# A change to a kernel

A Trainium2 kernel in Tile. Each change is traced through the code before it is run; then its result is given, and at the end why.

## The inputs

From the reference program:

~~~python
D_MODEL = 1024
BATCH = 1
SEQ = 128
DEPTH = 2
DEC_BATCH = 1
DEC_SEQ = 1024
PAST_LEN = 128
GRID_W = 64
D_FF = 4 * D_MODEL
EPS = 1e-6
D_RNN = D_MODEL // 2
RNN_BLOCKS = 8
RNN_BLOCK = D_RNN // RNN_BLOCKS
CONV_W = 4
LRU_C = 8.0
D_POOL = D_MODEL // 2
POOL_WINDOWS = (2, 4, 8, 16)
POOL_GROUP = D_POOL // len(POOL_WINDOWS)
N_HEADS = 16
QK_NOPE = 64
QK_ROPE = 32
V_HEAD = 64
Q_RANK = 384
KV_RANK = 256
ROPE_BASE = 10000.0
Q_BLOCK = 128
kernel_name = "hybrid_rglru_pool_mla_dit_step"
~~~

The reference program's inputs, by name, type and shape:

~~~text
x_prompt: float32 [1, 128, 1024]
x_sample: float32 [1, 1024, 1024]
state_l0_lru: float32 [1, 2, 512]
cache_l1_ckv: float32 [1, 128, 256]
cache_l1_kpe: float32 [1, 128, 32]
c: float32 [1, 1024]
c_ctx: float32 [1024]
l0_w_mod: float32 [1024, 6144]
l0_b_mod: float32 [6144]
l0_g_mix: float32 [1024]
l0_g_ffn: float32 [1024]
l0_w_in: float32 [1024, 1536]
l0_conv_w: float32 [4, 512]
l0_conv_b: float32 [512]
l0_lru_w_a: float32 [2, 8, 64, 64]
l0_lru_b_a: float32 [2, 512]
l0_lru_w_i: float32 [2, 8, 64, 64]
l0_lru_b_i: float32 [2, 512]
l0_lru_lam: float32 [2, 512]
l0_pool_w: float32 [4, 128, 128]
l0_pool_scale: float32 [512]
l0_w_out: float32 [1024, 1024]
l0_ffn_w1: float32 [1024, 4096]
l0_ffn_w2: float32 [4096, 1024]
l1_w_mod: float32 [1024, 6144]
l1_b_mod: float32 [6144]
l1_g_mix: float32 [1024]
l1_g_ffn: float32 [1024]
l1_w_in: float32 [1024, 672]
l1_g_q: float32 [384]
l1_w_qb: float32 [384, 1536]
l1_g_kv: float32 [256]
l1_w_kvb: float32 [256, 2048]
l1_w_out: float32 [1024, 1024]
l1_ffn_w1: float32 [1024, 4096]
l1_ffn_w2: float32 [4096, 1024]
g_final: float32 [1024]
~~~

## The kernel

This version passes the check below.

~~~python
import numpy as np
import concourse.bass as bass
import concourse.tile as tile
from concourse import mybir
from concourse.masks import make_identity
F32 = mybir.dt.float32
F32R = mybir.dt.float32r
AF = mybir.ActivationFunctionType
OP = mybir.AluOpType
AX = mybir.AxisListType
PSUM = bass.MemoryType.PSUM
DRAM = bass.MemoryType.DRAM
_E = mybir.EngineType
MANUAL = {_E.PE, _E.DVE}
P = 128
D = 1024
KT = D // P
NS = 1024
NP = 128
T = NS + NP
CH = 384
NC = T // CH
SPLIT = NS - 2 * CH
GAP = 8
TL = T + GAP
POFF = NS + GAP
LCH = [(0, 384), (384, 384), (768, 392)]
PADW = TL + 16
NK = T + NP
DFF = 4096
EPS = 1e-6
HEADS = 16
QR = 384
KVR = 256
SCALE = 96.0 ** -0.5
WINDOWS = (2, 4, 8, 16)
V_BMOD = [0, 48]
V_GMIX = [96, 112]
V_GFFN = [104, 120]
V_GFIN = 128
V_CW = 136
V_CB = 152
V_BA = 156
V_BI = 164
V_LAM = 172
V_PS = 180
V_H0 = 184
V_GQ = 192
V_GKV = 195
V_N = 200
SB, TB, GB, OB = 3, 3, 1, 1
ORDER = {"pe": "Q0 Q1 Q2 T0 T1 T2 P F", "act": "Y X H0 H1 E0 E1 E2 H2", "ve": "Y X M0 M1 M2 B L0 L1 L2"}
def body(tc, A, O):
    with tc.manual_schedule(engines={mybir.EngineType.PE}):
        emit(tc, A, O)
def emit(tc, A, O):
    nc = tc.nc
    act = nc.scalar.activation
    ve = nc.vector
    po = nc.gpsimd
    mm = nc.tensor.matmul
    def pool(name, bufs=1, side="left", space=None):
        kw = dict(name=name, bufs=bufs, reuse_waits="tile")
        if space is not None:
            kw["space"] = space
        if space != DRAM:
            kw["side"] = side
        else:
            kw.pop("reuse_waits")
        return tc.tile_pool(**kw)
    class Scope:
        def __init__(self, *a, **k):
            self.cm = pool(*a, **k)
            self.p = self.cm.__enter__()
            self.n = a[0]
            self.i = 0
        def t(self, shape, dt=F32, tag=None, bufs=None):
            self.i += 1
            nm = f"{self.n}_{tag or 't'}_{self.i}"
            kw = dict(name=nm)
            kw["tag"] = tag or nm
            if bufs is not None:
                kw["bufs"] = bufs
            return self.p.tile(list(shape), dt, **kw)
        def close(self):
            self.cm.__exit__(None, None, None)
    cs = Scope("const")
    dr = Scope("dram", space=DRAM)
    wp = Scope("w")
    state = dict(ps=Scope("ps", space=PSUM), wl=Scope("wl"))
    def bank():
        return state["ps"].t([P, 512], tag="b", bufs=8)
    cond = cs.t([P, KT, 2])
    nc.sync.dma_start(cond, A["cond"])
    vec = cs.t([P, V_N])
    nc.sync.dma_start(vec, A["vecs"])
    ident = cs.t([P, P])
    make_identity(nc, ident)
    ones = cs.t([P, P])
    ve.memset(ones, 1.0)
    epst = cs.t([P, 1])
    ve.memset(epst, EPS)
    edge = cs.t([P, 4, 16])
    gq = cs.t([P, 3])
    ve.tensor_scalar(gq, vec[:, V_GQ:V_GQ + 3], SCALE, None, op0=OP.mult)
    sil = cs.t([P, KT, 2])
    act(sil, cond, AF.Silu)
    mod = [cs.t([P, 48, 2]) for _ in range(2)]
    sc_mix = [cs.t([P, KT, 2]) for _ in range(2)]
    sc_ffn = [cs.t([P, KT, 2]) for _ in range(2)]
    def split(hi, lo, src, eng=ve):
        if eng is None:
            po.tensor_scalar(hi, src, 1.0, 0.0, op0=OP.mult, op1=OP.add)
            eng = po
        else:
            act(hi, src, AF.Copy)
        eng.tensor_tensor(lo, src, hi.bitcast(F32), op=OP.subtract)
    def mm3(out, wh, wl, hh, hl, start, stop):
        mm(out, wh, hh, start=start, stop=False)
        mm(out, wh, hl, start=False, stop=False)
        mm(out, wl, hh, start=False, stop=stop)
    def load(src, cols=1024, scope=None):
        raw = (scope or wp).t([P, 1024], tag="raw", bufs=8 if scope else 3)
        nc.sync.dma_start(raw[:, :cols], src)
        return raw[:, :cols]
    def parts(raw, scope=None, tag="hl", bufs=3, eng=ve):
        s = scope or state["wl"]
        cols = raw.shape[-1]
        h = s.t([P, cols], F32R, tag=tag + "h", bufs=bufs)
        l = s.t([P, cols], F32R, tag=tag + "l", bufs=bufs)
        split(h, l, raw, eng=eng)
        return h, l
    def unit(src, cols=1024, scope=None, tag="hl", bufs=3):
        return parts(load(src, cols), scope, tag, bufs)
    def mod_scale(l, which):
        o, g0, f0 = ((sc_mix, V_GMIX, 8), (sc_ffn, V_GFFN, 32))[which]
        g = vec[:, g0[l]:g0[l] + KT].unsqueeze(2).to_broadcast([P, KT, 2])
        ve.scalar_tensor_tensor(o[l], mod[l][:, f0:f0 + KT, :], 1.0, g, op0=OP.add, op1=OP.mult)
    def mod_steps(l, r, scope=None):
        pm = bank()
        ve.memset(pm, 0.0)
        for k in range(KT):
            raw = load(A[f"w_mod{l}"][k * P:(k + 1) * P, r * 1024:(r + 1) * 1024], scope=scope)
            for hf in range(2):
                g = 32 * (2 * (k % 2) + hf)
                mm(pm[g:g + 2, :], sil[:, k, :], raw[:, hf * 512:(hf + 1) * 512],
                   start=k < 2, stop=k >= KT - 2, tile_position=(0, g))
            yield
        row = (scope or wp).t([P, 512], tag="raw", bufs=8 if scope else 3)
        act(row, pm, AF.Copy)
        tp = bank()
        for b in range(4):
            nc.tensor.transpose(tp[:, b * P:(b + 1) * P], row[:, b * P:(b + 1) * P], ident)
        tv = tp.rearrange("p (b g s) -> p g b s", g=4, s=32)
        dst = mod[l][:, r * 8:(r + 1) * 8, :].rearrange("p (h b) q -> p h b q", h=2)
        bm = vec[:, V_BMOD[l] + r * 8:V_BMOD[l] + (r + 1) * 8].rearrange("p (h b) -> p h b", h=2)
        ve.tensor_tensor(dst, tv[:, 0:2, :, 0:2], bm.unsqueeze(3).to_broadcast([P, 2, 4, 2]), op=OP.add)
        ve.tensor_tensor(dst, tv[:, 2:4, :, 0:2], dst, op=OP.add)
        if r in (1, 4):
            mod_scale(l, r // 4)
        yield
    def mod_slow(l, r, s):
        acc = [s.t([P, CH], tag="acc", bufs=2) for _ in range(2)]
        for k in range(KT):
            raw = s.t([P, CH], tag="sq", bufs=2)
            nc.sync.dma_start(raw, A[f"w_mod{l}"][k * P:(k + 1) * P, r * CH:(r + 1) * CH])
            for q in range(2):
                if k == 0:
                    ve.tensor_scalar(acc[q], raw, sil[:, k, q:q + 1], None, op0=OP.mult)
                else:
                    ve.scalar_tensor_tensor(acc[q], raw, sil[:, k, q:q + 1], acc[q], op0=OP.mult, op1=OP.add)
        pm = bank()
        ve.memset(pm, 0.0)
        yield
        for q in range(2):
            mm(pm[32 * q:32 * q + 2, :CH], ones[:, 0:2], acc[q], start=True, stop=True, tile_position=(0, 32 * q))
        row = s.t([P, CH], tag="rs", bufs=2)
        act(row, pm[:, :CH], AF.Copy)
        yield
        tp = bank()
        for b in range(3):
            nc.tensor.transpose(tp[:, b * P:(b + 1) * P], row[:, b * P:(b + 1) * P], ident)
        tv = tp[:, :CH].rearrange("p (b g s) -> p b g s", g=4, s=32)
        bm = vec[:, V_BMOD[l] + r * 3:V_BMOD[l] + (r + 1) * 3]
        ve.tensor_tensor(mod[l][:, r * 3:(r + 1) * 3, :], tv[:, :, 0:2, 0], bm.unsqueeze(2).to_broadcast([P, 3, 2]),
                         op=OP.add)
    def run(*gens):
        for g in gens:
            for _ in g:
                pass
    def groups(c):
        if c < NC - 1:
            return [(0, CH, 0)]
        return [(0, SPLIT, 0), (SPLIT, CH, 1)]
    class Norm:
        def __init__(self, n, scope):
            self.n, self.s = n, scope
            self.acc, self.rs = {}, {}
        def square(self, c, x, eng=po, acc=None):
            if c not in self.acc:
                self.acc[c] = self.s.t([P, CH], tag="acc", bufs=2) if acc is None else acc
                act(self.acc[c], x, AF.Square)
            else:
                q = self.s.t([P, CH], tag="sq", bufs=2)
                act(q, x, AF.Square)
                eng.tensor_tensor(self.acc[c], self.acc[c], q, op=OP.add)
        def stat(self, c, then=None, inplace=False):
            yield 2.5
            a = self.acc.pop(c)
            b = bank()
            for j in range(CH // P):
                mm(b[:, j:j + 1], a[:, j * P:(j + 1) * P], ones[:, 0:1], start=True, stop=True)
            col = cs.t([P, 4], tag="col", bufs=2)[:, :CH // P]
            act(col, b[:, :CH // P], AF.Sqrt, bias=epst, scale=1.0 / self.n)
            ve.reciprocal(col, col)
            for j in range(CH // P):
                ve.tensor_scalar(a[:, j * P:(j + 1) * P], ident, col[:, j:j + 1], None, op0=OP.mult)
            yield 1.8
            b = bank()
            for j in range(CH // P):
                mm(b[:, j * P:(j + 1) * P], ones, a[:, j * P:(j + 1) * P], start=True, stop=True)
            self.rs[c] = a if inplace else self.s.t([P, CH], tag="rs", bufs=2)
            act(self.rs[c], b[:, :CH], AF.Copy)
            if then:
                then(c)
    def modulate(norm, x, c, hs, l, ffn, lo_eng=(po, ve), inplace=False):
        scl = (sc_ffn if ffn else sc_mix)[l]
        sh0 = 24 if ffn else 0
        hh, hl = hs[c]
        for k in range(KT):
            xn = x[c][:, k, :]
            if not inplace:
                xn = norm.s.t([P, CH], tag="xn", bufs=2)
                ve.tensor_tensor(xn, x[c][:, k, :], norm.rs[c], op=OP.mult)
            for a, b, g in groups(c):
                ve.tensor_scalar(xn[:, a:b], xn[:, a:b], scl[:, k, g:g + 1],
                                 mod[l][:, sh0 + k, g:g + 1], op0=OP.mult, op1=OP.add)
            split(hh[:, k, :], hl[:, k, :], xn, eng=lo_eng[k % len(lo_eng)])
    ahead = []
    def tick(us):
        for g in list(ahead):
            g[1] -= us
            if g[1] <= 0:
                g[1] = next(g[0], None)
                if g[1] is None:
                    ahead.remove(g)
    def begin(g):
        ahead.append([g, next(g)])
    class Tail:
        def __init__(self, norm, x, apply=None):
            self.norm, self.x, self.apply, self.due = norm, x, apply, []
        def after(self, c, m):
            self.norm.square(c, self.x[c][:, m, :])
            if m == KT - 1:
                begin(self.norm.stat(c, self.ready))
        def ready(self, c):
            if self.apply:
                self.apply(c)
            else:
                self.due.append(c)
    def accum(x, b, m, c, gate, gap=0):
        for a, e, g in groups(c):
            o = gap if g else 0
            xv = x[c][:, m, a:e]
            ve.scalar_tensor_tensor(xv, b[:, a + o:e + o], gate[:, m, g:g + 1], xv, op0=OP.mult, op1=OP.add)
    def project(u, hs, c):
        b = bank()
        wh, wl = u
        hh, hl = hs[c]
        for k in range(KT):
            mm3(b[:, :CH], wh[:, k * P:(k + 1) * P], wl[:, k * P:(k + 1) * P], hh[:, k, :], hl[:, k, :],
                k == 0, k == KT - 1)
        tick(3.9)
        return b
    def chunk_pairs(s, n):
        return [(s.t([P, KT, CH], F32R), s.t([P, KT, CH], F32R)) for _ in range(n)]
    ht = Scope("ht")
    hs = chunk_pairs(ht, NC)
    sg = Scope("gslot", side="right")
    gslot = lambda: sg.t([P, PADW], tag="g", bufs=4)
    ns = Scope("n0", side="right")
    xin = [ns.t([P, KT, CH]) for _ in range(NC)]
    nm = Norm(D, ns)
    def first_norm(c):
        for k in range(KT):
            nm.square(c, xin[c][:, k, :], eng=(ve, po)[k % 2])
        yield from nm.stat(c)
        for k in range(KT):
            ve.tensor_tensor(xin[c][:, k, :], xin[c][:, k, :], nm.rs[c], op=OP.mult)
    w0 = lambda m: unit(A["w_in0"][m])
    lam = vec[:, V_LAM:V_LAM + 8]
    kap = cs.t([P, 8])
    kap2 = cs.t([P, 8])
    lst = cs.t([P, 8])
    tl = cs.t([P, 4, 8])
    l0, l1, l2, l3 = (tl[:, j, :] for j in range(4))
    def decay():
        act(l0, lam, AF.Abs)
        act(l1, l0, AF.Tanh, scale=1.0 / 16)
        ve.tensor_scalar(l2, l1, 1.0, None, op0=OP.add)
        ve.reciprocal(l3, l2)
        ve.tensor_scalar(l2, l1, -1.0, 1.0, op0=OP.mult, op1=OP.add)
        ve.tensor_tensor(l0, l2, l3, op=OP.mult)
        for _ in range(3):
            ve.tensor_tensor(l0, l0, l0, op=OP.mult)
        ve.tensor_scalar(l1, l0, 2.0, None, op0=OP.add)
        ve.reciprocal(l2, l1)
        ve.tensor_tensor(l1, l0, l2, op=OP.mult)
        ve.tensor_tensor(l2, l1, l1, op=OP.mult)
        ve.memset(l3, 1.0 / 15)
        for j in (13, 11, 9, 7, 5, 3, 1):
            ve.tensor_tensor(l3, l3, l2, op=OP.mult)
            ve.tensor_scalar(l3, l3, 1.0 / j, None, op0=OP.add)
        ve.tensor_tensor(l3, l3, l1, op=OP.mult)
        ve.tensor_scalar(l2, lam, -1.0, 0.0, op0=OP.mult, op1=OP.max)
        ve.scalar_tensor_tensor(kap, l3, 2.0, l2, op0=OP.mult, op1=OP.add)
        ve.tensor_scalar(kap, kap, 4.0, None, op0=OP.mult)
        ve.tensor_scalar(kap2, kap, -2.0, None, op0=OP.mult)
    st = Scope("start", side="right")
    decay()
    with tc.manual_schedule(engines={mybir.EngineType.SP}):
        ms = mod_steps(0, 1, st)
        for _ in range(KT):
            next(ms)
        nc.sync.dma_start(xin[0], A["x"][0])
        run(ms)
        u3 = {3: w0(11)}
        ms = mod_steps(0, 0, st)
        nst = first_norm(0)
        for k in range(KT):
            next(ms)
            if k in (0, 1, 5):
                next(nst, None)
        nc.sync.dma_start(xin[1], A["x"][1])
        u3[2] = w0(10)
        u3[1] = w0(9)
        nc.sync.dma_start(xin[2], A["x"][2])
        nc.sync.dma_start(edge, A["edge"])
    run(nst)
    run(ms)
    st.close()
    modulate(nm, xin, 0, hs, 0, False, inplace=True)
    def evac(dst, off, b, c, f):
        act(dst[:, off + c * CH:off + c * CH + (CH if c < 2 else SPLIT)], b[:, :(CH if c < 2 else SPLIT)], f)
        if c == 2:
            act(dst[:, off + POFF:off + POFF + NP], b[:, SPLIT:CH], f)
    def pads(t, p0):
        po.memset(t[:, 0:p0], 0.0)
        po.memset(t[:, p0 + NS:p0 + POFF], 0.0)
        po.memset(t[:, p0 + TL:PADW], 0.0)
    pbs = {}
    for g in (3, 2, 1):
        pbs[g] = gslot()
        pads(pbs[g], 8)
    n1, n2 = first_norm(1), first_norm(2)
    def first_units(*cm):
        for c, m in cm:
            evac(pbs[m], 8, project(u3[m], hs, c), c, AF.Copy)
    next(n1)
    first_units((0, 3))
    next(n1)
    first_units((0, 2))
    run(n1)
    modulate(nm, xin, 1, hs, 0, False, inplace=True)
    next(n2)
    first_units((0, 1))
    next(n2)
    first_units((1, 3))
    run(n2)
    modulate(nm, xin, 2, hs, 0, False, inplace=True)
    ns.close()
    u = w0(8)
    first_units((1, 2), (1, 1), (2, 3), (2, 2), (2, 1))
    sr = Scope("ring", side="right")
    sl = Scope("slots", side="right")
    ring = lambda: sr.t([P, TL], tag="r", bufs=10)
    cslot = lambda: sl.t([P, PADW], tag="c", bufs=4)
    def conv(m, xr):
        xc = cslot()[:, :TL]
        ve.tensor_scalar(xc, xr[:, 0:TL], vec[:, V_CW + m:V_CW + m + 1], vec[:, V_CB + m:V_CB + m + 1],
                         op0=OP.mult, op1=OP.add)
        for k in range(1, 4):
            ve.scalar_tensor_tensor(xc, xr[:, k:k + TL], vec[:, V_CW + 4 * k + m:V_CW + 4 * k + m + 1], xc,
                                    op0=OP.mult, op1=OP.add)
        return xc
    def gates(m, xc):
        xh = sl.t([P, TL], F32R, tag="xh", bufs=1)
        xl = sl.t([P, TL], F32R, tag="xl", bufs=1)
        split(xh, xl, xc, eng=po)
        gh, gl = parts(load(A["w_gate"][m], 512), sl, "wg", 1)
        yield
        out = []
        for d in range(2):
            for g in range(2):
                wc = slice((2 * d + g) * P, (2 * d + g + 1) * P)
                bias = vec[:, (V_BA, V_BI)[g] + 4 * d + m:(V_BA, V_BI)[g] + 4 * d + m + 1]
                z = ring()
                for o, n in LCH:
                    b = bank()
                    mm3(b[:, :n], gh[:, wc], gl[:, wc], xh[:, o:o + n], xl[:, o:o + n], True, True)
                    act(z[:, o:o + n], b[:, :n], AF.Sigmoid, bias=bias)
                out.append(z)
        yield out
    hst = {}
    def lru(m, xc, z):
        R, I = [z[0], z[2]], [z[1], z[3]]
        S = [ring() for _ in range(2)]
        Q = [ring() for _ in range(2)]
        for d in range(2):
            act(S[d], R[d], AF.Tanh, scale=kap[:, 4 * d + m:4 * d + m + 1])
        for d in range(2):
            act(R[d], R[d], AF.Exp, scale=kap2[:, 4 * d + m:4 * d + m + 1])
        for d in range(2):
            po.tensor_scalar(R[d], R[d], 1.0, 1.0, op0=OP.mult, op1=OP.add)
            ve.scalar_tensor_tensor(Q[d], S[d], 1.0, R[d], op0=OP.add, op1=OP.mult)
            ve.scalar_tensor_tensor(R[d], Q[d], -4.0, R[d], op0=OP.add, op1=OP.mult)
            po.tensor_scalar(Q[d], R[d], -0.5, -1.0, op0=OP.mult, op1=OP.add)
            po.tensor_tensor(I[d], I[d], xc, op=OP.mult)
        for d in range(2):
            last = act(S[d], S[d], AF.Sqrt)
        for d in range(2):
            ve.scalar_tensor_tensor(S[d], S[d], -0.5, R[d], op0=OP.mult, op1=OP.mult)
            ve.tensor_tensor(I[d], S[d], I[d], op=OP.mult)
            h = R[d]
            for a, e, init in ((0, NS, vec[:, V_H0 + 4 * d + m:V_H0 + 4 * d + m + 1]), (POFF, TL, 0.0)):
                r = slice(a, e) if d == 0 else slice(e - 1, a - 1 if a else None, -1)
                ve.tensor_tensor_scan(h[:, r], Q[d][:, r], I[d][:, r], init, op0=OP.mult, op1=OP.add)
        ve.tensor_copy(lst[:, m:m + 1], R[0][:, TL - 1:TL])
        ve.tensor_copy(lst[:, 4 + m:5 + m], R[1][:, POFF:POFF + 1])
        for a, e in ((0, NS), (POFF, TL)):
            ve.tensor_tensor(xc[:, a:e], R[0][:, a:e], R[1][:, a:e], op=OP.add)
        hst[m] = xc
        return last
    def rnn_out(m, y):
        act(y[:, :TL], y[:, :TL], AF.Gelu_apprx_tanh)
        for a, e in ((0, NS), (POFF, TL)):
            ve.tensor_tensor(y[:, a:e], hst[m][:, a:e], y[:, a:e], op=OP.mult)
    def windows(g, pb):
        w = WINDOWS[g]
        tmp = [cslot(), cslot()]
        cur, k, n, i = pb, 1, PADW, 0
        while k < w:
            nx = tmp[i % 2]
            n -= k
            (po, ve)[i % 2].tensor_tensor(nx[:, :n], cur[:, :n], cur[:, k:k + n], op=OP.add)
            cur, k, i = nx, 2 * k, i + 1
        s0 = 8 - w // 2
        for off, j in ((0, 0), (POFF, 0), (NS - 8, 8), (TL - 8, 8)):
            e = cur[:, s0 + off:s0 + off + 8]
            po.tensor_tensor(e, e, edge[:, g, j:j + 8], op=OP.mult)
        d = tmp[i % 2][:, :TL]
        ve.scalar_tensor_tensor(d, cur[:, s0:s0 + TL], 1.0 / w, pb[:, 8:8 + TL], op0=OP.mult, op1=OP.subtract)
        dh = sl.t([P, TL], F32R, tag="xh", bufs=1)
        dl = sl.t([P, TL], F32R, tag="xl", bufs=1)
        split(dh, dl, d, eng=po)
        yield
        for o, n in LCH:
            b = bank()
            mm3(b[:, :n], pw[0][:, g * P:(g + 1) * P], pw[1][:, g * P:(g + 1) * P],
                dh[:, o:o + n], dl[:, o:o + n], True, True)
            act(pb[:, o:o + n], b[:, :n], AF.Copy, scale=vec[:, V_PS + g:V_PS + g + 1])
        nc.sync.dma_start(pd[g][:, :NS], pb[:, :NS])
        nc.sync.dma_start(pd[g][:, NS:], pb[:, POFF:TL])
        yield
    mods = iter([s for r in (2, 3, 4, 5) for s in [(r, i) for i in range(KT + 1)]])
    mgen = {}
    def mod_bg(n):
        for _ in range(n):
            s = next(mods, None)
            if s is not None:
                if s[0] not in mgen:
                    mgen[s[0]] = mod_steps(0, s[0])
                next(mgen[s[0]])
    pd = dr.t([4, P, T])
    pw = parts(load(A["w_pool"], 512), sl, "wg", 1)
    wnd = {g: windows(g, pbs[g]) for g in (3, 2, 1)}
    next(wnd[3])
    ys, xr, xcs, gl_ = {}, {}, {}, {}
    def gate_products(m):
        return lru(m, xcs[m], next(gl_[m]))
    def hook(w, c):
        nonlocal last
        if c:
            mod_bg(2)
        if w == 8 and c == 2:
            wnd[0] = windows(0, pbs[0])
        at = {(8, 1): 3, (0, 0): 2, (0, 2): 1, (1, 1): 0}.get((w, c))
        if at is not None:
            next(wnd[at])
            if at:
                next(wnd[at - 1])
        if w < 4 and c == 2:
            xcs[w] = conv(w, xr[w])
        g = {(2, 0): (None, 0), (2, 2): (0, 1), (3, 2): (1, 2), (4, 2): (2, 3), (5, 2): (3, None)}.get((w, c))
        if g:
            if g[0] is not None:
                last = gate_products(g[0])
            if g[1] is not None:
                gl_[g[1]] = gates(g[1], xcs[g[1]])
                next(gl_[g[1]])
    last = None
    order = (8, 0, 1, 2, 3, 4, 5, 6, 7)
    for i, w in enumerate(order):
        if i + 1 < len(order):
            un = w0(order[i + 1])
        else:
            us0 = [unit(A["l0_w_out"][k * P:(k + 1) * P, :]) for k in (4, 5)]
        if w == 8:
            dst, off = pbs.setdefault(0, gslot()), 8
        elif w < 4:
            dst, off = xr.setdefault(w, gslot()), 2
        else:
            dst, off = ys.setdefault(w - 4, gslot()), 0
        if off:
            pads(dst, off)
        else:
            po.memset(dst[:, NS:POFF], 0.0)
        for c in range(NC):
            evac(dst, off, project(u, hs, c), c, AF.Copy)
            hook(w, c)
        u = un
    with tc.issue_after(last.ins if hasattr(last, "ins") else last):
        for m in range(4):
            rnn_out(m, ys[m])
    mod_bg(99)
    sl.close()
    sr.close()
    ht.close()
    sw = Scope("wo", side="right")
    pair = lambda: (sw.t([P, D], F32R), sw.t([P, D], F32R))
    far = [pair() for _ in range(3)]
    late = [pair() for _ in range(2)]
    xs_ = Scope("x")
    x = [xs_.t([P, KT, CH]) for _ in range(NC)]
    nsc = Scope("nt")
    nm = Norm(D, nsc)
    tail = Tail(nm, x)
    def out_proj(rounds, gate, scope, tail, between):
        for r, (ks, weights, source) in enumerate(rounds):
            us = weights()
            yt = {}
            for c in range(NC):
                for k in ks:
                    yh = scope.t([P, CH], F32R, tag="yh", bufs=8)
                    yl = scope.t([P, CH], F32R, tag="yl", bufs=8)
                    for a, e, src in source(k, c):
                        split(yh[:, a:e], yl[:, a:e], src, eng=(po, ve)[k % 2])
                    yt[k] = (yh, yl)
                between(r, c)
                for m in range(KT):
                    b = bank()
                    for j, k in enumerate(ks):
                        mm3(b[:, :CH], us[j][0][:, m * P:(m + 1) * P], us[j][1][:, m * P:(m + 1) * P],
                            *yt[k], j == 0, j == len(ks) - 1)
                    tick(2.0)
                    accum(x, b, m, c, gate)
                    if r == len(rounds) - 1:
                        tail.after(c, m)
    def into(t, src):
        raw = load(src)
        split(t[0], t[1], raw)
        return t
    h0 = Scope("ht0a")
    hs = chunk_pairs(h0, 1)
    bs = Scope("mix")
    def pooled(k, c):
        t = nsc.t([P, CH], tag=("xn", "sq")[k % 2], bufs=2)
        nc.sync.dma_start(t, pd[k - 4][:, c * CH:(c + 1) * CH])
        return [(0, CH, t)]
    def recurrent(k, c):
        return [(a, e, ys[k][:, c * CH + a + g * GAP:c * CH + e + g * GAP]) for a, e, g in groups(c)]
    wo = lambda k: A["l0_w_out"][k * P:(k + 1) * P, :]
    def load_x(r, c):
        if r == 0:
            for j in range(2):
                nc.sync.dma_start(x[c][:, 4 * j:4 * j + 4, :], A["x"][c][:, 4 * j:4 * j + 4, :])
        elif c == 0:
            nc.sync.dma_start(O["lru"], lst)
    out_proj([((4, 5, 6, 7), lambda: us0 + [into(late[j], wo(6 + j)) for j in range(2)], pooled),
              ((0, 1, 2, 3), lambda: [into(far[j], wo(j)) for j in range(3)] + [unit(wo(3))], recurrent)],
             mod[0][:, 16:24, :], bs, tail, load_x)
    bs.close()
    sw.close()
    sg.close()
    def ffn(l, x, hs, tail, slow):
        fs = Scope(f"ffn{l}")
        fw = Scope(f"fw{l}", side="right")
        gate = mod[l][:, 40:48, :]
        nf = DFF // 256
        sg = None
        def up(c, w1):
            r = fs.t([P, 2, CH], tag="r", bufs=2)
            for j in range(2):
                b = project(w1[j], hs, c)
                act(r[:, j, :], b[:, :CH], AF.Relu)
            ah = fs.t([P, 2, CH], F32R, tag="ah", bufs=3)
            al = fs.t([P, 2, CH], F32R, tag="al", bufs=3)
            act(ah, r, AF.Square)
            po.tensor_tensor(r, r, r, op=OP.mult)
            ve.tensor_tensor(al, r, ah.bitcast(F32), op=OP.subtract)
            if sg:
                next(sg, None)
            return ah, al
        def down(c, w2, a, last):
            for m in range(KT):
                b = bank()
                for j in range(2):
                    mm3(b[:, :CH], w2[j][0][:, m * P:(m + 1) * P], w2[j][1][:, m * P:(m + 1) * P],
                        a[0][:, j, :], a[1][:, j, :], j == 0, j == 1)
                tick(1.0)
                accum(x, b, m, c, gate)
                if last:
                    tail.after(c, m)
        for f in range(nf):
            w1 = [unit(A[f"ffn1_{l}"][2 * f + j], scope=fw, tag="w1", bufs=3) for j in range(2)]
            w2 = [unit(A[f"l{l}_ffn_w2"][(2 * f + j) * P:(2 * f + j + 1) * P, :]) for j in range(2)]
            last = f == nf - 1
            a = {}
            for c in range(NC):
                a[c] = up(c, w1)
                if last and c:
                    down(c - 1, w2, a[c - 1], True)
            if sg:
                run(sg)
                sg = None
            if slow and not last:
                sg = slow(f)
                next(sg)
            for c in range(NC - 1 if last else 0, NC):
                down(c, w2, a[c], last)
        fw.close()
        fs.close()
    def enter_ffn(l, tail, hs):
        ap = lambda c: modulate(tail.norm, x, c, hs, l, True)
        for c in tail.due:
            ap(c)
        tail.apply = ap
    ht = Scope("ht1")
    hs += chunk_pairs(ht, 2)
    enter_ffn(0, tail, hs)
    xd = dr.t([NC, P, KT, CH])
    od = dr.t([D, T])
    rld = dr.t([HEADS, T])
    def spill(c):
        modulate(nm, x, c, hs, 1, False)
        nc.sync.dma_start(xd[c], x[c])
    def slow(f):
        for r in ([0, 1] if f == 0 else [f + 1]):
            yield from mod_slow(1, r, nsc)
            if r in (5, 13):
                mod_scale(1, r // 13)
    tail1 = Tail(nm, x, spill)
    ffn(0, x, hs, tail1, slow)
    kv = Scope("kv", side="right")
    cvh = kv.t([P, 2, NK], F32R)
    cvl = kv.t([P, 2, NK], F32R)
    ld = Scope("l1", side="right")
    cqr = ld.t([P, 3, T])
    kpr = ld.t([P, T])[64:128]
    cvr = ld.t([P, 2, NK])
    nc.sync.dma_start(cvr[:, :, NS:NS + NP], A["cckv"])
    split(cvh[:, :, NS:NS + NP], cvl[:, :, NS:NS + NP], cvr[:, :, NS:NS + NP])
    nkv = Norm(KVR, nsc)
    nq = Norm(QR, nsc)
    def kv_pieces(c):
        return [(0, CH, c * CH)] if c < 2 else [(0, SPLIT, 2 * CH), (SPLIT, CH, T)]
    def kv_apply(c):
        for a, e, o in kv_pieces(c):
            for k in range(2):
                v = cvr[:, k, o:o + e - a]
                ve.scalar_tensor_tensor(v, v, vec[:, V_GKV + k:V_GKV + k + 1], nkv.rs[c][:, a:e],
                                        op0=OP.mult, op1=OP.mult)
                split(cvh[:, k, o:o + e - a], cvl[:, k, o:o + e - a], v, eng=po)
    def q_scaled(c):
        for k in range(3):
            v = cqr[:, k, c * CH:(c + 1) * CH]
            ve.scalar_tensor_tensor(v, v, gq[:, k:k + 1], nq.rs[c], op0=OP.mult, op1=OP.mult)
    qacc = first_kv = first_q = None
    for m0 in (0, 3):
        us = [unit(A["w_in1"][m0 + j]) for j in range(3)]
        for c in range(NC):
            cols = slice(c * CH, (c + 1) * CH)
            for j in range(3):
                b = project(us[j], hs, c)
                if m0 == 0 and j == 0:
                    act(kpr[:, cols], b[:64, :CH], AF.Copy)
                elif m0 == 0:
                    for a, e, o in kv_pieces(c):
                        act(cvr[:, j - 1, o:o + e - a], b[:, a:e], AF.Copy)
                    nkv.square(c, cvr[:, j - 1, c * CH:(c + 1) * CH] if c < 2 else b[:, :CH])
                else:
                    act(cqr[:, j, cols], b[:, :CH], AF.Copy)
                    if c == 2 and j == 0:
                        first_kv = load(A["w_kvb"][0])
                        first_q = load(A["w_qb"][0], 768)
                        qacc = wp.t([P, 1024], tag="raw", bufs=3)[:, :CH]
                    nq.square(c, cqr[:, j, cols], acc=qacc)
            begin(nkv.stat(c, kv_apply) if m0 == 0 else nq.stat(c, q_scaled, inplace=c == 2))
    nc.sync.dma_start(O["ckv"], cvr[:, :, T:NK])
    nc.sync.dma_start(O["kpe"], kpr[:32, NS:T])
    ht.close()
    h0.close()
    nsc.close()
    xs_.close()
    state["wl"].close()
    ab = Scope("att")
    cqh = ab.t([P, 3, T], F32R)
    cql = ab.t([P, 3, T], F32R)
    wkv, wq, vraw, vt, qt = {}, {}, {}, {}, {}
    def kv_weights(g, raw, eng):
        wkv[g] = parts(raw, ab, "wkv", 1, eng)
    def q_weights(g, raw, eng):
        wq[g] = parts(raw, ab, "wq", 1, eng)
    kv_weights(0, first_kv, ve)
    q_weights(0, first_q, ve)
    state["g"] = bank
    def v_proj(q4, t):
        wh, wl = wkv[q4]
        if t == 0:
            vraw[q4] = ab.t([P, NK // P, 256], tag="vr", bufs=1)
        b = state["g"]()
        for i in range(2):
            ts_ = slice((2 * t + i) * P, (2 * t + i + 1) * P)
            for k in range(2):
                vs = slice(k * 512 + 256, k * 512 + 512)
                mm3(b[:, i * 256:(i + 1) * 256], cvh[:, k, ts_], cvl[:, k, ts_], wh[:, vs], wl[:, vs],
                    k == 0, k == 1)
        yield
        act(vraw[q4][:, 2 * t:2 * t + 2, :], b.rearrange("p (a b) -> p a b", a=2), AF.Copy)
    def v_split(h):
        src = vraw[h // 4][:, :, (h % 4) * 64:(h % 4 + 1) * 64]
        vt[h] = aw.t([P, NK // P, P], F32R, tag="v", bufs=2)
        po.tensor_scalar(vt[h][:, :, 0:64], src, 1.0, 0.0, op0=OP.mult, op1=OP.add)
        po.tensor_tensor(vt[h][:, :, 64:128], src, vt[h][:, :, 0:64].bitcast(F32), op=OP.subtract)
    def k_proj(p2, c, eng=None):
        wh, wl = wkv[p2 // 2]
        pr = 2 * (p2 % 2)
        o = slice(c * 256, (c + 1) * 256)
        b = state["g"]()
        for k in range(2):
            ws = slice(k * 512 + (p2 % 2) * P, k * 512 + (p2 % 2) * P + P)
            mm3(b[:, :256], wh[:, ws], wl[:, ws], cvh[:, k, o], cvl[:, k, o], k == 0, k == 1)
        yield
        half = [b[64 * i:64 * i + 64, :256] for i in range(2)]
        if eng is None:
            raw = aw.t([64, 2, 256], tag="qf", bufs=1)
            for i in range(2):
                act(raw[:, i, :], half[i], AF.Copy)
            half = [raw[:, i, :] for i in range(2)]
        for i in range(2):
            kh, kl = (t[0:64, o] for t in kt_[pr + i])
            split(kh, kl, half[i], eng=eng)
    def q_proj(h, c):
        wh, wl = wq[h // 2]
        b = state["g"]()
        for k in range(3):
            ws = slice(k * 256 + (h % 2) * P, k * 256 + (h % 2) * P + P)
            mm3(b[:, :CH], wh[:, ws], wl[:, ws], cqh[:, k, c * CH:(c + 1) * CH], cql[:, k, c * CH:(c + 1) * CH],
                k == 0, k == 2)
        yield
        qf = aw.t([P, CH], tag="qf", bufs=1)
        ve.tensor_tensor(qf, b[:, :CH], tab[:, c * CH:(c + 1) * CH], op=OP.mult)
        qh = aw.t([P, CH], F32R, tag="qh", bufs=4)
        ql = aw.t([P, CH], F32R, tag="ql", bufs=4)
        split(qh, ql, qf, eng=po)
        qt[h, c] = (qh, ql)
    SCH = [(0, CH, CH), (CH, CH, CH), (2 * CH, CH, CH)]
    class Block:
        def __init__(self, h, blk):
            self.h, self.blk = h, blk
            self.chunks = SCH if blk < 8 else [(NS, 256, P)]
            self.n = len(self.chunks)
            self.nks = (3, 3, 3) if blk < 8 else (1,)
            self.mx = aw.t([P, 4], tag="mx", bufs=4)
            self.sc, self.pt, self.tp = {}, {}, {}
        def score(self, i):
            o, w, u = self.chunks[i]
            q = qt[self.h, self.blk // 3]
            kk = kt_[(self.h // 2 % 2) * 2 + self.h % 2]
            qs = slice(self.blk % 3 * P, (self.blk % 3 + 1) * P)
            b = sbank("s", SB)
            mm3(b[:, :w], q[0][:, qs], q[1][:, qs], kk[0][:, o:o + w], kk[1][:, o:o + w], True, True)
            self.sc[i] = (b[:, w - u:w], u)
        def top(self, i):
            ve.tensor_reduce(self.mx[:, i:i + 1], self.sc[i][0], axis=AX.X, op=OP.max)
        def bias(self):
            self.nb = aw.t([P, 1], tag="nb", bufs=4)
            ve.tensor_reduce(self.nb, self.mx[:, 0:self.n], axis=AX.X, op=OP.max, negate=True)
        def exp(self, i):
            if i < self.n:
                v, w = self.sc[i]
                self.pt[i] = aw.t([P, CH], tag="p", bufs=5)
                act(self.pt[i][:, :w], v, AF.Exp, bias=self.nb,
                    accum_out=lsum[:, self.h, self.blk, i:i + 1])
        def transpose(self, g):
            nk = self.nks[g]
            b = sbank("t", TB)
            for i in range(nk):
                nc.tensor.transpose(b[:, i * P:(i + 1) * P], self.pt[g][:, i * P:(i + 1) * P], ident)
            self.tp[g] = b[:, :nk * P].rearrange("p (a q) -> p a q", a=nk)
        def high(self, g, hi, j):
            act(hi[g][:, :self.nks[g], j * P:(j + 1) * P], self.tp[g], AF.Copy)
        def rest(self, g, hi, lo, j):
            s_ = (slice(None), slice(0, self.nks[g]), slice(j * P, (j + 1) * P))
            ve.tensor_tensor(lo[g][s_], self.tp[g], hi[g][s_].bitcast(F32), op=OP.subtract)
    def pv(h, nk, hi, lo, q0, n):
        v = vt[h]
        b = sbank("o", OB)
        def half(part):
            for k in range(nk):
                kt = k if nk > 1 else 9
                mm(b[:, :n], v[:, kt, :], part[k // 3][:, k % 3, :n],
                   start=part is hi and k == 0, stop=part is lo and k == nk - 1)
        half(hi)
        if nk > 1:
            yield
        half(lo)
        yield
        t2 = aw.t([64, 256], tag="o2", bufs=1)
        act(t2[:, :n], b[64:128, :n], AF.Copy)
        o = aw.t([64, 256], tag="o", bufs=2)
        ve.tensor_tensor(o[:, :n], b[0:64, :n], t2[:, :n], op=OP.add)
        nc.sync.dma_start(od[h * 64:(h + 1) * 64, q0:q0 + n], o[:, :n])
    aw = None
    v0 = [v_proj(0, t) for t in range(NK // P // 2)]
    run(*v0[:2])
    tick(2.6)
    tab = ab.t([P, T])
    nc.sync.dma_start(tab, A["rope"])
    lsum = ab.t([P, HEADS, 9, 3])
    po.memset(lsum, 0.0)
    kt_ = [(ab.t([P, NK], F32R), ab.t([P, NK], F32R)) for _ in range(4)]
    n2 = Scope("n2", side="right")
    kp = n2.t([P, NK])[64:128]
    kq = n2.t([P, NS])[64:128]
    ks = n2.t([P, NS])[64:128]
    ve.tensor_tensor(kq, kpr[:, :NS], tab[64:128, :NS], op=OP.mult)
    for r in (0, 32):
        act(ks[r:r + 32], kq[32 - r:64 - r], AF.Copy)
        nc.sync.dma_start(kp[r:r + 32, NS:NS + NP], A["ckpe"])
        ve.tensor_copy(kp[r:r + 32, T:NK], kpr[:32, NS:T])
    ve.tensor_tensor(kp[:, :NS], kq, ks, op=OP.add)
    split(kt_[0][0][64:128, :], kt_[0][1][64:128, :], kp)
    def rope_rows(j):
        for i in range(2):
            po.tensor_scalar(kt_[j][i][64:128, :], kt_[0][i][64:128, :].bitcast(F32), 1.0, 0.0, op0=OP.mult, op1=OP.add)
    def split_q(c):
        cols = slice(c * CH, (c + 1) * CH)
        for k in range(3):
            split(cqh[:, k, cols], cql[:, k, cols], cqr[:, k, cols], eng=(po, ve)[k % 2])
    split_q(0)
    split_q(1)
    run(*v0[2:4])
    while ahead:
        tick(2.6)
    split_q(2)
    run(v0[4])
    n2.close()
    ld.close()
    aw = Scope("aw")
    run(*[k_proj(0, c, ve) for c in range(NK // 256)])
    run(*[q_proj(0, c) for c in range(NC)])
    v_split(0)
    state["ps"].close()
    pS = Scope("pS", space=PSUM)
    def sbank(tag, bufs):
        return pS.t([P, 512], tag=tag, bufs=bufs)
    state["g"] = lambda: sbank("g", GB)
    def row_sums(k):
        lt = aw.t([P, 18], tag="lt", bufs=2)
        ve.tensor_reduce(lt.rearrange("p (h b) -> p h b", h=2), lsum[:, 2 * k:2 * k + 2], axis=AX.X, op=OP.add)
        ve.reciprocal(lt, lt)
        yield
        b = state["g"]()
        nc.tensor.transpose(b[:18, :P], lt, ident)
        yield
        lrow = aw.t([18, P], tag="lr", bufs=2)
        act(lrow, b[:18, :P], AF.Copy)
        nc.sync.dma_start(rld[2 * k:2 * k + 2, :].rearrange("h (b q) -> (h b) q", q=P), lrow)
    def plan():
        at = {}
        for h in range(1, HEADS):
            at[h - 1, 7] = (q_proj, h, 1)
            at[h - 1, 8] = (q_proj, h, 2)
            at[h - 1, 3 if h % 2 == 0 else 1] = (q_proj, h, 0)
        for p2 in range(1, HEADS // 2):
            h = 2 * p2 - 2
            ks = ((h, 0), (h, 2), (h, 3), (h, 5), (h + 1, 0)) if p2 % 2 == 0 else (
                (h, 2), (h, 4), (h + 1, 1), (h + 1, 2), (h + 1, 5))
            for c, s in enumerate(ks):
                at[s] = (k_proj, p2, c)
            if p2 % 2 == 0:
                for t, s in enumerate(((h, 4), (h, 6), (h + 1, 1), (h + 1, 2), (h + 1, 6))):
                    at[s] = (v_proj, p2 // 2, t)
        return at
    def merge(ops, deps):
        seqs = [[t for t in o.split() if t in ops] for o in ORDER.values()]
        done = set()
        while any(seqs):
            for q in seqs:
                t = q[0] if q else None
                if t and all(t not in o[1:] for o in seqs) and all(d in done or d not in ops for d in deps.get(t, ())):
                    ops[t]()
                    done.add(t)
                    for o in seqs:
                        if o and o[0] == t:
                            o.pop(0)
                    break
            else:
                raise AssertionError(seqs)
    def attention():
        steps = [(h, blk) for h in range(HEADS) for blk in range(9)]
        at = plan()
        cur = Block(0, 0)
        for g in range(3):
            cur.score(g)
            cur.top(g)
        cur.bias()
        for g in range(3):
            cur.exp(g)
        half, out, evac_ = [], [], []
        carry = {}
        rk = rq = rs = None
        deps = {"B": ("M0", "M1", "M2"), "F": ("X",), "P": ("Y",)}
        for g in range(3):
            deps[f"k{g}"] = (f"j{g}",)
            deps[f"T{g}"] = (f"k{g}",)
            deps.update({f"H{g}": (f"T{g}",), f"L{g}": (f"H{g}",), f"M{g}": (f"Q{g}",), f"E{g}": ("B",)})
        for i, (h, blk) in enumerate(steps):
            if blk == 0 and h % 4 == 1 and h + 3 < HEADS:
                rk = load(A["w_kvb"][(h + 3) // 4])
            if blk == 0 and h % 2 == 0 and h + 2 < HEADS:
                rq = load(A["w_qb"][(h + 2) // 2], 768)
            nxt = Block(*steps[i + 1]) if i + 1 < len(steps) else None
            if blk == 8 or blk % 2 == 0:
                hi = [aw.t([P, 3, 256], F32R, tag="ph", bufs=6) for _ in cur.nks]
                lo = [aw.t([P, 3, 256], F32R, tag="pl", bufs=6) for _ in cur.nks]
            j = blk % 2 if blk < 8 else 0
            fill = None
            if (h, blk) in at:
                f, x0, x1 = at[h, blk]
                fill = f(x0, x1)
            if h % 2 and h > 1 and blk in (3, 4):
                if blk == 3:
                    rs = row_sums(h // 2 - 1)
                    next(rs)
                else:
                    assert fill is None
                    fill = rs
            ops = {}
            for g in range(len(cur.nks)):
                ops[f"T{g}"] = lambda g=g: cur.transpose(g)
                ops[f"H{g}"] = lambda g=g, c=cur, hi=hi, j=j: c.high(g, hi, j)
                ops[f"L{g}"] = lambda g=g, c=cur, hi=hi, lo=lo, j=j: c.rest(g, hi, lo, j)
            if nxt:
                for g in range(nxt.n):
                    ops[f"Q{g}"] = lambda g=g: nxt.score(g)
                    ops[f"M{g}"] = lambda g=g: nxt.top(g)
                    ops[f"E{g}"] = lambda g=g: nxt.exp(g)
                ops["B"] = nxt.bias
            if evac_:
                ops["X"] = lambda q=evac_: run(*q)
            if out:
                ops["Y"] = lambda q=out: run(*q)
            evac_, out = [], []
            if half:
                kind, gen = half.pop(0)
                ops["P"] = lambda: next(gen)
                if kind:
                    out.append(gen)
            if fill:
                ops["F"] = lambda: next(fill)
                evac_.append(fill)
            if blk == 8:
                half.append((1, pv(h, 1, hi, lo, NS, P)))
            elif blk % 2:
                g_ = pv(h, 9, hi, lo, (blk - 1) * P, 256)
                half += [(0, g_), (1, g_)]
            ops.update(carry)
            carry = {}
            for g in range(3):
                for a_, b_ in (("L", "k"), ("H", "j")):
                    if any(f"{b_}{g}" in o for o in ORDER.values()) and f"{a_}{g}" in ops:
                        carry[f"{b_}{g}"] = ops.pop(f"{a_}{g}")
            merge(ops, deps)
            if i in (1, 3, 5):
                rope_rows((i + 1) // 2)
            if h + 1 < HEADS and blk == (7 if h % 4 == 3 else 3):
                v_split(h + 1)
            if blk == 7 and rk is not None:
                kv_weights((h + 3) // 4, rk, None)
                rk = None
            if blk == 8 and rq is not None:
                q_weights((h + 2) // 2, rq, None)
                rq = None
            cur = nxt
        for g_ in sorted(carry):
            carry[g_]()
        run(*out)
        for kind, g_ in half:
            next(g_)
            if kind:
                run(g_)
    with tc.manual_schedule(engines=MANUAL):
        attention()
    run(row_sums(HEADS // 2 - 1))
    pS.close()
    aw.close()
    ab.close()
    kv.close()
    state["ps"] = Scope("ps2", space=PSUM)
    state["wl"] = Scope("wl2")
    xs_ = Scope("x2")
    x = [xs_.t([P, KT, CH]) for _ in range(NC)]
    nsc = Scope("nt2")
    nm = Norm(D, nsc)
    tail = Tail(nm, x)
    sw = Scope("wo1", side="right")
    early = [pair() for _ in range(2)]
    far = [pair() for _ in range(3)]
    of = Scope("of", side="right")
    h0 = Scope("ht2a")
    hs = chunk_pairs(h0, 1)
    bs = Scope("mix1")
    wo = lambda k: A["l1_w_out"][k * P:(k + 1) * P, :]
    def heads(k, c):
        cols = slice(c * CH, (c + 1) * CH)
        f = of.t([P, CH], tag="of", bufs=4)
        nc.sync.dma_start(f, od[k * P:(k + 1) * P, cols])
        rl = of.t([P, CH], tag="rl", bufs=4)
        for j in range(2):
            nc.sync.dma_start(rl[64 * j:64 * j + 64, :], rld[2 * k + j:2 * k + j + 1, cols].to_broadcast([64, CH]))
        ve.tensor_tensor(f, f, rl, op=OP.mult)
        return [(0, CH, f)]
    def load_x(r, c):
        if r == 0:
            nc.sync.dma_start(x[c], xd[c])
    out_proj([((0, 1, 2, 3), lambda: [into(early[j], wo(j)) for j in range(2)] + [unit(wo(k)) for k in (2, 3)], heads),
              ((4, 5, 6, 7), lambda: [into(far[j], wo(4 + j)) for j in range(3)] + [unit(wo(7))], heads)],
             mod[1][:, 16:24, :], bs, tail, load_x)
    bs.close()
    of.close()
    sw.close()
    ht = Scope("ht2")
    hs += chunk_pairs(ht, 2)
    enter_ffn(1, tail, hs)
    def final(c):
        for k in range(KT):
            ve.scalar_tensor_tensor(x[c][:, k, :], x[c][:, k, :], vec[:, V_GFIN + k:V_GFIN + k + 1], nm.rs[c],
                                    op0=OP.mult, op1=OP.mult)
            if k % 4 == 3:
                nc.sync.dma_start(O["y"][c][:, k - 3:k + 1, :], x[c][:, k - 3:k + 1, :])
    end = Tail(nm, x, final)
    ffn(1, x, hs, end, None)
    while ahead:
        tick(9)
    ht.close()
    h0.close()
    nsc.close()
    xs_.close()
    state["wl"].close()
    state["ps"].close()
    wp.close()
    dr.close()
    cs.close()
def _cols(v):
    return np.asarray(v).reshape(-1, P).T
def _units(w):
    k, m = w.shape
    return np.ascontiguousarray(w.reshape(k // P, P, m // P, P).transpose(2, 1, 0, 3).reshape(m // P, P, -1))
def layout(i):
    f = np.float32
    i = {k: np.asarray(v) for k, v in i.items()}
    A = {}
    xx = np.concatenate([i["x_sample"][0], i["x_prompt"][0]], 0)
    A["x"] = np.ascontiguousarray(xx.T.reshape(KT, P, NC, CH).transpose(2, 1, 0, 3))
    A["cond"] = np.ascontiguousarray(
        np.stack([i["c"][0].reshape(KT, P).T, i["c_ctx"].reshape(KT, P).T], -1))
    v = np.zeros((P, V_N), f)
    def put(o, a):
        a = _cols(a)
        v[:, o:o + a.shape[1]] = a
    for l in range(2):
        put(V_BMOD[l], i[f"l{l}_b_mod"])
        put(V_GMIX[l], i[f"l{l}_g_mix"])
        put(V_GFFN[l], i[f"l{l}_g_ffn"])
        A[f"w_mod{l}"] = i[f"l{l}_w_mod"]
        A[f"ffn1_{l}"] = _units(i[f"l{l}_ffn_w1"])
        A[f"l{l}_ffn_w2"] = i[f"l{l}_ffn_w2"]
        A[f"l{l}_w_out"] = i[f"l{l}_w_out"]
    put(V_GFIN, i["g_final"])
    put(V_CW, i["l0_conv_w"])
    put(V_CB, i["l0_conv_b"])
    put(V_BA, i["l0_lru_b_a"])
    put(V_BI, i["l0_lru_b_i"])
    put(V_LAM, i["l0_lru_lam"])
    put(V_PS, i["l0_pool_scale"])
    put(V_H0, i["state_l0_lru"][0])
    put(V_GQ, i["l1_g_q"])
    put(V_GKV, i["l1_g_kv"])
    A["vecs"] = v
    e = np.ones((4, 16), f)
    for g, w in enumerate(WINDOWS):
        left, right = w // 2, w - 1 - w // 2
        for t in range(8):
            e[g, t] = f(w) / f(min(t, left) + 1 + right)
            e[g, 8 + t] = f(w) / f(left + 1 + min(7 - t, right))
    A["edge"] = np.ascontiguousarray(np.broadcast_to(e, (P, 4, 16)))
    A["w_in0"] = _units(i["l0_w_in"])
    wg = np.zeros((4, P, 4, P), f)
    for m in range(4):
        for d in range(2):
            for g, nm in enumerate(("l0_lru_w_a", "l0_lru_w_i")):
                for b in range(2):
                    wg[m, 64 * b:64 * b + 64, 2 * d + g, 64 * b:64 * b + 64] = i[nm][d, 2 * m + b]
    A["w_gate"] = wg.reshape(4, P, 512)
    A["w_pool"] = np.ascontiguousarray(i["l0_pool_w"].transpose(1, 0, 2).reshape(P, 512))
    swap = np.array([r + 8 if r % 16 < 8 else r - 8 for r in range(32)])
    w = i["l1_w_in"]
    kpe = w[:, QR + KVR:]
    A["w_in1"] = _units(np.concatenate(
        [kpe, kpe[:, swap], np.zeros((D, 64), f), w[:, QR:QR + KVR], w[:, :QR]], 1))
    wq = i["l1_w_qb"].reshape(QR, HEADS, 96)
    nope, pe = wq[..., :64], wq[..., 64:]
    parts = []
    for h in range(HEADS):
        parts.append(np.concatenate([nope[:, h], pe[:, h], pe[:, h][:, swap]], 1))
    wq = np.stack(parts, 1).reshape(3, P, HEADS // 2, 256)
    A["w_qb"] = np.ascontiguousarray(wq.transpose(2, 1, 0, 3).reshape(HEADS // 2, P, 768))
    wk = i["l1_w_kvb"].reshape(2, P, 4, 4, 2, 64)
    A["w_kvb"] = np.ascontiguousarray(wk.transpose(2, 1, 0, 4, 3, 5).reshape(4, P, 1024))
    A["cckv"] = np.ascontiguousarray(i["cache_l1_ckv"][0].T.reshape(2, P, NP).transpose(1, 0, 2))
    A["ckpe"] = np.ascontiguousarray(i["cache_l1_kpe"][0].T)
    inv = (f(10000.0) ** (-np.arange(0, 16, 2, dtype=f) / f(16))).astype(f)
    t = np.arange(NS)
    ang = [(t // 64).astype(f)[:, None] * inv, (t % 64).astype(f)[:, None] * inv]
    cos = np.ones((32, T), f)
    sin = np.zeros((32, T), f)
    for r in range(32):
        a = ang[r // 16][:, r % 8]
        cos[r, :NS] = np.cos(a)
        sin[r, :NS] = np.sin(a) * (f(-1) if r % 16 < 8 else f(1))
    one = np.ones((64, T), f)
    A["rope"] = np.concatenate([one, cos, sin])
    return A
OUTS = {"y": (NC, P, KT, CH), "lru": (P, 8), "ckv": (P, 2, NP), "kpe": (32, NP)}
def unlayout(r):
    y = np.asarray(r["y"]).transpose(2, 1, 0, 3).reshape(D, T).T
    lru = np.asarray(r["lru"]).T.reshape(1, 2, 512)
    ckv = np.asarray(r["ckv"]).transpose(2, 1, 0).reshape(1, NP, KVR)
    kpe = np.asarray(r["kpe"]).T[None]
    c = np.ascontiguousarray
    return c(y[None, NS:]), c(y[None, :NS]), c(lru), c(ckv), c(kpe)
def kernel(**inputs):
    import concourse.bacc as bacc
    from concourse.bass_utils import run_bass_kernel_spmd
    nc = bacc.Bacc("TRN2", target_bir_lowering=False, num_devices=1)
    arrays = {k: np.ascontiguousarray(v) for k, v in layout(inputs).items()}
    A = {k: nc.dram_tensor("in_" + k, v.shape, mybir.dt.from_np(v.dtype), kind="ExternalInput").ap()
         for k, v in arrays.items()}
    O = {k: nc.dram_tensor("out_" + k, s, F32, kind="ExternalOutput").ap() for k, s in OUTS.items()}
    with tile.TileContext(nc, schedule_with_timeline_sim=True) as tc:
        body(tc, A, O)
    r = run_bass_kernel_spmd(nc, [{"in_" + k: v for k, v in arrays.items()}], core_ids=[0])
    return unlayout({k: r.results[0]["out_" + k] for k in OUTS})
~~~

## The check

Each version is built for the chip and then run in the instruction-level simulator with its race detector on. The run must end, and the outputs must be finite and agree with the reference within bounds. A version can fail by a data race, a semaphore race, a deadlock, NaN or inf, wrong values, a read of memory that it has not written, or a refusal by the build. The simulator fills memory that was never written with NaN and refuses most reads of bytes that still belong to an earlier tile. Tile gives a tile its slot at its first write; tiles of one tag take their slots in the order in which the code first writes them, while other ready work may be reordered; a deadlock over slots is found when the kernel is built.

## Change 1, to the kernel above

~~~diff
--- before.py
+++ after.py
@@ -535,6 +535,9 @@
     nsc = Scope("nt")
     nm = Norm(D, nsc)
     tail = Tail(nm, x)
+    first = []
+    def ffn_up(l, f, **kw):
+        return [unit(A[f"ffn1_{l}"][2 * f + j], **kw) for j in range(2)]
     def out_proj(rounds, gate, scope, tail, between):
         for r, (ks, weights, source) in enumerate(rounds):
             us = weights()
@@ -576,6 +579,8 @@
                 nc.sync.dma_start(x[c][:, 4 * j:4 * j + 4, :], A["x"][c][:, 4 * j:4 * j + 4, :])
         elif c == 0:
             nc.sync.dma_start(O["lru"], lst)
+        elif c == 1:
+            first.extend(ffn_up(0, 0))
     out_proj([((4, 5, 6, 7), lambda: us0 + [into(late[j], wo(6 + j)) for j in range(2)], pooled),
               ((0, 1, 2, 3), lambda: [into(far[j], wo(j)) for j in range(3)] + [unit(wo(3))], recurrent)],
              mod[0][:, 16:24, :], bs, tail, load_x)
@@ -585,6 +590,7 @@
     def ffn(l, x, hs, tail, slow):
         fs = Scope(f"ffn{l}")
         fw = Scope(f"fw{l}", side="right")
+        up_kw = dict(scope=fw, tag="w1", bufs=3)
         gate = mod[l][:, 40:48, :]
         nf = DFF // 256
         sg = None
@@ -612,21 +618,22 @@
                 if last:
                     tail.after(c, m)
         for f in range(nf):
-            w1 = [unit(A[f"ffn1_{l}"][2 * f + j], scope=fw, tag="w1", bufs=3) for j in range(2)]
-            w2 = [unit(A[f"l{l}_ffn_w2"][(2 * f + j) * P:(2 * f + j + 1) * P, :]) for j in range(2)]
+            w1 = ffn_up(l, f, **up_kw) if f else [first.pop(0) for _ in range(2)]
+            w2 = [unit(A[f"l{l}_ffn_w2"][(2 * f + j) * P:(2 * f + j + 1) * P, :], **(up_kw if j and not f else {}))
+                  for j in range(2)]
             last = f == nf - 1
             a = {}
             for c in range(NC):
                 a[c] = up(c, w1)
-                if last and c:
-                    down(c - 1, w2, a[c - 1], True)
+                if c and (last or f == 0):
+                    down(c - 1, w2, a[c - 1], last)
             if sg:
                 run(sg)
                 sg = None
             if slow and not last:
                 sg = slow(f)
                 next(sg)
-            for c in range(NC - 1 if last else 0, NC):
+            for c in range(NC - 1 if last or f == 0 else 0, NC):
                 down(c, w2, a[c], last)
         fw.close()
         fs.close()
@@ -1035,6 +1042,8 @@
     def load_x(r, c):
         if r == 0:
             nc.sync.dma_start(x[c], xd[c])
+        elif c == 1:
+            first.extend(ffn_up(1, 0))
     out_proj([((0, 1, 2, 3), lambda: [into(early[j], wo(j)) for j in range(2)] + [unit(wo(k)) for k in (2, 3)], heads),
               ((4, 5, 6, 7), lambda: [into(far[j], wo(4 + j)) for j in range(3)] + [unit(wo(7))], heads)],
              mod[1][:, 16:24, :], bs, tail, load_x)
~~~

### Trace

1. Hunks, in order.
- a: adds the list `first` and `ffn_up`, two `unit` calls.
- b: layer 0 `load_x`, at r=1, c=1, loads the f=0 `w1` pair with default arguments: scope `state["wl"]`, tags `hlh`/`hll`, bufs 3, staged through tag `raw` (`wp`, bufs 3).
- c: `up_kw` names scope `fw`, tags `w1h`/`w1l`, bufs 3.
- d: at f=0, `w1` comes from `first`; `w2[1]` goes to `fw`/`w1`; `down` is interleaved with `up`. Touches `ah`, `al`, `r`, PSUM tag `b` (bufs 8), `x`.
- e: layer 1 `load_x` does as b, in scope `wl2`.

2. Does `first` hold the right units? `between(r, c)` runs once per (r, c). Layer 0: r=0 loads x, (1,0) stores `lru`, (1,1) extends. Layer 1: r=0 takes the first branch, so only (1,1) extends. Each `ffn` pops two at f=0, leaving the list empty. The order j=0,1 matches the old comprehension, and `l` is 0, then 1. `state["wl"]` is closed only after `ffn` in both layers. The [P, 1024] tiles add no tag and no slot; `fw` keeps 3+3 slots. No space growth.

3. Tag `hl`, layer 0, in write order. Before `out_proj`: w_in0 units, then `us0` = two tiles, U4 and U5. Round 0's `weights()` adds none, since `into` writes `late`. Round 1 adds W3 = `unit(wo(3))`, so U4, U5, W3 fill three slots, the earlier w_in0 units being released after their projections. At (1,1) come F0 and F1. They need the slots of U4 and U5, whose last readers are the round 0 matmuls (`us[j]`, c=2, m=7). Those stand earlier on PE and read nothing from F0 or F1, so the slots free. Live set: W3, F0, F1, exactly three.

4. Tag `hl` inside `ffn`, f=0. `w2[0]`: `j and not f` is false, so it takes `hl`. It needs W3's slot, released after round 1, c=2, m=7. Its first PE reader, `down(0)`, comes later. Live: F0, F1, w2[0]. `w2[1]` goes to `fw`, tag `w1`, which is empty. Had it gone to `hl`, it would need F0's slot, held until `up(2)`, while `down(0)` precedes `up(2)` on PE; the `up_kw` clause removes that cycle.

5. f=1 and later. `w1` takes two `w1` tiles; with the f=0 `w2[1]` that makes three. `w2` takes two `hl` tiles: the first needs F0 released, the second F1. Both are last read in `up(2)` of f=0, ahead of every f=1 matmul. At f=2, `w1[0]` needs the slot of f=0's `w2[1]` (last read `down(2)`, f=0), `w1[1]` that of f=1's `w1[0]`. `w2[0]` reuses f=0's `w2[0]` slot, `w2[1]` f=1's `w2[0]` slot, freed at `down(2)` of f=1. At f=15 the pattern is that of f=2. Every release lies earlier in PE order than the first reader of the new tile.

6. Tag `raw`. Each raw tile that `unit` or `into` loads is read by `act(hi, src, AF.Copy)` and the `ve` subtract. Round 1 loads four: three `into(far)` and W3. The two new loads need earlier raw tiles released; W3's split needs only a w_in0 slot. The new splits wait on round 0 matmuls, which precede them in program order. The next raw users are the f=0 `w2` loads; `w2[0]`'s split waits for W3's release, and the round 1 matmuls need no raw tile. No cycle over `raw`.

7. Neighbours on ACT and DVE of the new splits. Before them: the `yh`/`yl` splits for (1,1). Tags `yh`/`yl` have bufs 8, four per chunk, so chunk 1 reuses the slots of round 0, c=2. After them: `accum` on DVE and `square` on ACT. The new split waits only on work earlier in the program, so it cannot block something it depends on. The `w2[1]` write into `fw` follows `sw.close()` and `sg.close()`, whose readers are `out_proj` work. The operands are SBUF F32 to F32R on ACT and DVE, both inputs starting at partition 0.

8. Does the earlier `down` change `x[c]` before `modulate` has read it? The statistics are deferred through `ahead`. Round 1 ticks 2.0 per m. `begin(stat(c))` comes after m=7 with 2.5. For c=0: chunk 1, m=0 leaves 0.5, m=1 fires, 1.8 is set, m=2 finishes and appends 0 to `due`. c=1 finishes likewise during chunk 2. `enter_ffn` modulates chunks 0 and 1 and sets `tail.apply`. Chunk 2 is pending at 2.5. In `up(0)`: the first `project` ticks 3.9 and runs the first half; the second ticks 3.9 and finishes, calling `modulate` for c=2. Trace order at f=0 is then `up(0)`, `up(1)`, `down(0)`, `up(2)`, `down(1)`, `down(2)`. All three `hs[c]` are written in program order before `down(0)`, and `hs[2]` before `up(2)`. `modulate` writes `xn`, not `x`, and Tile orders `accum`'s write of `x[c]` after that read. Closed.

9. Coverage of `down`. f=0: in-loop c-1 = 0, 1, then `range(2, 3)` gives 2; `last` is false because nf = 16, so no `tail.after` fires. f=1..14: `range(0, 3)`, unchanged. f=15: in-loop calls pass `last` = True as before, then chunk 2. Each chunk gets each f once, in ascending f. `ah`/`al` (bufs 3) hold at most three tiles per f, released before f+1's writes in PE order.

10. The `slow` generator and PSUM. At f=0 `sg` is None during `up`; `slow(0)` starts after `down(1)`. `next(sg)` allocates `pm` and memsets it. Before its matmul: `down(2)` takes 8 banks, then `up(0)` of f=1 takes 2. With bufs 8, does the eighth bank wait for `pm`? The passing code puts 24+2 banks between the same two points, so this count needs resolving. Tile gives a slot at first write, from the free pool. `pm` holds one slot, and each `down` bank is released by its `accum`, so seven slots circulate. Ten banks fit as 26 did. At f=1, `next(sg)` advances once per `up` and `run(sg)` finishes r=1, as before. The tags `acc`, `sq`, `rs` in `nsc`: chunk 2's stat and modulate were traced in `up(0)`, ahead of `mod_slow`'s writes. The start flags of every matmul group are untouched.

11. Layer 1. `wl2` tag `hl`: round 0 holds wo(2), wo(3); round 1 adds wo(7); F0 and F1 take the two round 0 slots. The count is three, as in step 3, and steps 4 to 6 repeat. `slow` is None. The tick pattern is that of step 8: `mod[1]` is finished by `slow` in layer 0, and chunk 2 is modulated in `up(0)`.

12. Weighing. No new read lacks an earlier writer, values are unchanged, and space is unchanged. The riskiest access is the f=0 `w2` allocation with `hl` full; `**(up_kw if j and not f else {})` closes it by moving `w2[1]` to `fw`, while `w2[0]` waits only on W3's release. The residual risk is a slot deadlock from reordering on the non-manual engines, for which no cycle was found. The forecast is a pass.

Verdict before the run: it passes the check (chance of passing: 88 in 100).

### Result

The version passed the check.

## Why change 1 passed

A near version deadlocked:

~~~text
DeadlockException: Deadlock detected!
Tile wl_hlh_37_3408 (needed by I-3410, InstActivation from kernel.py::116) is waiting for a slot of tag 'hlh' of pool 'wl' (bufs=3); all of that tag's slots are held by wl_hlh_31_2957, wl_hlh_33_2963, wl_hlh_35_3402.
Tile w_raw_70_4374 (needed by I-4375, InstDMACopy from kernel.py::124) is waiting for a slot of tag 'raw' of pool 'w' (bufs=3); all of that tag's slots are held by w_raw_65_3406, w_raw_68_3898, w_raw_69_3904.
Tile nt_sq_79_4045 (needed by I-4046, InstDMACopy from kernel.py::166) is waiting for a slot of tag 'sq' of pool 'nt' (bufs=2); all of that tag's slots are held by nt_sq_77_4037, nt_sq_78_4041.
[cut]
~~~

From that version to this one:

~~~diff
--- before.py
+++ after.py
@@ -591,4 +591,5 @@
         fs = Scope(f"ffn{l}")
         fw = Scope(f"fw{l}", side="right")
+        up_kw = dict(scope=fw, tag="w1", bufs=3)
         gate = mod[l][:, 40:48, :]
         nf = DFF // 256
@@ -618,6 +619,7 @@
                     tail.after(c, m)
         for f in range(nf):
-            w1 = ffn_up(l, f, scope=fw, tag="w1", bufs=3) if f else [first.pop(0) for _ in range(2)]
-            w2 = [unit(A[f"l{l}_ffn_w2"][(2 * f + j) * P:(2 * f + j + 1) * P, :]) for j in range(2)]
+            w1 = ffn_up(l, f, **up_kw) if f else [first.pop(0) for _ in range(2)]
+            w2 = [unit(A[f"l{l}_ffn_w2"][(2 * f + j) * P:(2 * f + j + 1) * P, :], **(up_kw if j and not f else {}))
+                  for j in range(2)]
             last = f == nf - 1
             a = {}
~~~

The tight place is tags `hlh`/`hll` of pool `wl` (bufs=3). The change puts the f=0 `w1` pair there through `first.extend(ffn_up(0, 0))`, and `up(2)` still reads that pair. At f=0, `down(0)` now stands before `up(2)` on PE, whose order `manual_schedule` holds, and `down(0)` reads both `w2[0]` and `w2[1]`. With all four units in `hl`, four tiles must be live in three slots.

`**(up_kw if j and not f else {})` sends `w2[1]` to `fw`, tag `w1`, which is empty at f=0. `w2[0]` then waits only for the slot of `unit(wo(3))`, freed when `out_proj` ends.

The near version lacks that clause. Its message shows `wl_hlh_37_3408` waiting on `wl_hlh_31_2957`, `wl_hlh_33_2963` and `wl_hlh_35_3402`. Each unit takes two indices in `wl`. The twelve `w_in0` units, the two of `us0` and `unit(wo(3))` use 1 to 30, so 31 and 33 are the `w1` pair, 35 is `w2[0]`, and the waiting 37 is `w2[1]`. Its split needs an `hlh` slot that a `w1` unit holds, that slot needs `up(2)`, and `up(2)` stands behind `down(0)`. The `raw` and `sq` waits likely follow from that stall. The deadlock was found while building, so no program resulted.

The rule, from the code and the message: a tile keeps its slot until its last reader, and where the engine's order is fixed and no other slot of the tag can come free, that reader must not stand behind a reader of the waiting tile. In the original kernel `w1` lived in `fw`, so `hl` held only the two `w2` units. Chip: not run.

The trace in hindsight. Step 4 decided it: `w2[1]` in `hl` "would need F0's slot, held until `up(2)`, while `down(0)` precedes `up(2)` on PE", the cycle that the near version's message shows. Step 10 rested on Tile taking PSUM slots from a free pool, so that seven banks circulate while `pm` holds one; its counts of 8+2 and 24+2 banks stand. The pass settles that point for this build, and it settles step 12's doubt about a slot deadlock from reordering on the non-manual engines.

To carry over. When a weight load is moved earlier into another pool tag, or a consumer such as `down` is interleaved earlier on an engine with fixed order, count that tag's live tiles against `bufs`. Check that each awaited slot's last reader comes before the first reader of the waiting tile.
